# A change to a kernel

A Trainium2 kernel in raw Bass. Each change is traced through the code before it is run; then its result is given, and at the end why.

## The inputs

From the reference program:

~~~python
D_MODEL = 1024
BATCH = 1
SEQ = 256
DEPTH = 1
CTX_LEN = 256
GRID_W = 64
D_MIX = D_MODEL
ATTN_WIDTH = D_MIX // 2
SSM_WIDTH = D_MIX - ATTN_WIDTH
HEAD_DIM = 64
N_Q_HEADS = ATTN_WIDTH // HEAD_DIM
N_KV_HEADS = N_Q_HEADS // 4
KV_WIDTH = N_KV_HEADS * HEAD_DIM
Q_BLOCK = 128
ATTN_SCALE = HEAD_DIM ** -0.5
ROPE_THETA = 10000.0
ROPE_HALF = HEAD_DIM // 2
ROPE_FREQS = ROPE_HALF // 2
SSM_GROUP = 16
N_SSM_GROUPS = SSM_WIDTH // SSM_GROUP
SSM_STATE = 64
N_DIRS = 2
NORM_EPS = 1e-6
Q_END = ATTN_WIDTH
K_END = Q_END + KV_WIDTH
V_END = K_END + KV_WIDTH
GA_END = V_END + ATTN_WIDTH
U_END = GA_END + SSM_WIDTH
IN_WIDTH = U_END + SSM_WIDTH
kernel_name = 'hymba_gqa_s5_diffusion_layer'
~~~

The reference program's inputs, by name, type and shape:

~~~text
x: float32 [1, 256, 1024]
c: float32 [1, 1024]
ctx: float32 [1, 256, 1024]
c_ctx: float32 [1024]
w_ada: float32 [1, 1024, 3072]
b_ada: float32 [1, 3072]
pre_norm: float32 [1, 1024]
post_norm: float32 [1, 1024]
w_in: float32 [1, 1024, 2304]
q_norm: float32 [1, 64]
k_norm: float32 [1, 64]
ssm_lam_re: float32 [1, 2, 32, 64]
ssm_lam_im: float32 [1, 2, 32, 64]
ssm_log_dt: float32 [1, 2, 32]
ssm_b_re: float32 [1, 2, 32, 64, 16]
ssm_b_im: float32 [1, 2, 32, 64, 16]
ssm_c_re: float32 [1, 2, 32, 16, 64]
ssm_c_im: float32 [1, 2, 32, 16, 64]
ssm_d: float32 [1, 32, 16]
w_glu: float32 [1, 512, 512]
b_glu: float32 [1, 512]
w_out: float32 [1, 1024, 1024]
~~~

## The kernel

This version passes the check below. Parts that the changes do not touch are left out, as marked.

~~~python
from contextlib import ExitStack
import concourse.bass as bass
from concourse import mybir
ALU = mybir.AluOpType
ACT = mybir.ActivationFunctionType
F32 = mybir.dt.float32
F32R = mybir.dt.float32r
AX_X = mybir.AxisListType.X
P = 128
D = 1024
KT = D // P
S_LAT = 256
S_CTX = 256
TOK = S_CTX + S_LAT
HD = 64
NH = 8
NKV = 2
KEYT = TOK // P
EPS = 1e-6
G = 32
SP_ = 16
L = 8
NC = S_LAT // L
TAPS = L + 1
SEG = 4
NJ = NC // SEG
ROW = 2 * SEG * 2 * G
GW = G * SP_
SSM_N = 64
Q0, KV0, GA0, U0, GS0 = 0, 512, 768, 1280, 1792
BW = 256
BLK = KT * BW
SLOTS = 5
ADA = (0, 4, 1, 5, 2, 6, 3, 7)
STREAM = ([("ada", 0), ("ada", 4), ("u", 0), ("u", 1)] + [("ada", b) for b in ADA[2:]]
# ... lines 36 to 39 left out
SLOT = dict(zip(STREAM, (0, 1, 2, 3, 4, 0, 1, 4, 0, 1, 4, 0, 1, 2, 3, 4, 0, 1, 2, 3, 4, 0, 1, 2, 3, 4, 0, 1)))
BEFORE = {}
# ... lines 42 to 45 left out
def last_reader(key):
    kind, b = key
    if kind == "ada":
        return ("ada", ADA.index(b)) if b < 8 else ("gate", b - 8)
    return {"u": ("u", 3), "kv": ("kv", 3), "q": ("q", b), "ga": ("ga", 2 * b + 1),
            "gs": ("gs", 2 * b + 1), "T": ("y", 1), "glu": ("glu", 3)}[kind]
SPLIT = (("q", 0), ("q", 1), ("ga", 0), ("ga", 1), ("gs", 0), ("gs", 1))
USES = {}
RESULTS = {}
def _results():
    USES.clear()
    RESULTS.clear()
    def put(key, bank):
        USES[bank] = USES.get(bank, 0) + 1
        RESULTS[key] = (bank, USES[bank])
# ... lines 61 to 80 left out
    for n in range(2):
        put(("q", n), 5 + n)
    for n in range(4):
        put(("ga", n), (0, 1, 4, 7)[n])
    for n in range(4):
        put(("gs", n), (0, 1, 4, 7)[n])
    put(("kT", 0), 3)
    put(("qT", 0), 2)
    put(("qT", 1), 7)
    for n in range(2 * NH):
        put(("sc", n), 4 + n % 3)
        put(("pt", n), 2 + n % 2)
    for n in range(NH // 2):
        put(("o", n), 7)
    for kind, count in (("gate", 4), ("gb", 2), ("y", 2), ("yT", 2)):
        for n in range(count):
            put((kind, n), n % 2)
    for n in range(4):
        put(("glu", n), (0, 1, 6, 7)[n])
    for n in range(4):
        put(("out", n), (4, 5, 2, 3)[n])
_results()
BESIDE = [[("gate", 0), ("gate", 1)],
          [("gate", 2), ("gate", 3)], [], [], [], [], [("gb", 0)], [("gb", 1)], [("y", 0)], [], [("y", 1)]]
TWO_PI = 6.283185307179586
PI32 = 3.1415925
INV_2PI = 1.0 / TWO_PI
ROUND = 12582912.0
# ... lines 109 to 111 left out
MISC = 2
FIRST = {"cc": 2 * KT, "bias": 2 * KT, "pre": KT, "lam": 3 * G}
TABLES = {"quad": P, "id16": SP_, "d": 8, "bglu": 4, "rope": 4 * HD}
def bcast(ap, at, n):
    dims = [list(d) for d in ap.ap]
    dims.insert(at, [0, n])
    return bass.AP(ap.tensor, ap.offset, dims)
def columns(ap, widths):
    views, at = {}, 0
    for name, width in widths.items():
        views[name] = ap[:, at:at + width]
        at += width
    return views
def hymba_layer(nc, x, first_in, ctx_in, w_ada, b_ada_g, post, w_in, qk_norm, bc_in, w_glu, w_out,
                ident_in, tables_in, out):
    kernel_scratch = nc.dram_tensor("toeplitz_rows", [G, SP_, (2 * L - 1) * SP_], F32, kind="Internal")
    rows = kernel_scratch.ap()
    with ExitStack() as stack:
        def sb(name, *shape):
            return stack.enter_context(nc.sbuf_tensor(name, [P, *shape], F32))
        def sem(name):
            return stack.enter_context(nc.semaphore(name))
        def overlay(first, *rest):
            with nc.sbuf_tensor(first[0], [P, first[1]], first[2]) as under:
                pass
            return [under] + [stack.enter_context(nc.sbuf_tensor(name, [P, width], kind)) for name, width, kind in rest]
        ps = stack.enter_context(nc.psum_tensor("ps", [P, 8, 512], F32))
# ... lines 139 to 141 left out
        psi = sb("psi", 2, G, TAPS, SP_)
# ... lines 143 to 145 left out
        U = sb("U", G, 2 * NC)
# ... lines 147 to 149 left out
        V = sb("V", KEYT, NKV * HD)
        bc_mem = sb("bc_mem", 4, GW)
        bh = sb("bh", 2, GW + SP_)
# ... lines 153 to 160 left out
        ssq = sb("ssq", 40)
        rstd = sb("rstd", 40)
# ... lines 163 to 174 left out
        quad, id16, dcol, bglu, ropes = columns(tables, TABLES).values()
# ... lines 176 to 178 left out
        S = scan_mem[:, :].rearrange("p (j b s r g) -> p j b s r g", j=NJ, b=2, s=SEG, r=2)
# ... lines 180 to 196 left out
        merged = phi_mem[:, 0:2048].rearrange("p (k t) -> p k t", k=KT)
        hprev = phi_mem[:, 2048:4096].rearrange("p (c r g) -> p c r g", c=NC, r=2)
        PT = phi_mem[:, 4096:8192].rearrange("p (b h k t) -> p b h k t", b=2, h=2, k=KEYT)
        pool_t = pool_mem[:, 0:1024].rearrange("p (i n) -> p i n", i=2)
        m_rows = pool_mem[:, :].rearrange("p (g n) -> p g n", g=8)
        gate_m = bc_mem[:, 0:2, :].rearrange("p a b -> p (a b)")
        rot_b = gate_m[:, 0:640]
        post_b = bc_mem[:, 2:4, :].rearrange("p a b -> p (a b)")
        y_sb = hT_mem[:, 0:1024].rearrange("p (t g q) -> p t g q", g=8, t=L)
        yT = hT_mem[:, 1024:2048].rearrange("p (j t c) -> p j t c", j=4, t=L)
        gpost = hT_mem[:, 2048:3072]
        sig = hT_mem[:, 3072:4096].rearrange("p (i t c) -> p i t c", i=4, t=L)
        e_phi = kT[:, :].rearrange("p (t r g) -> p t r g", t=L, r=2)
# ... lines 210 to 216 left out
        skip = sb("skip", 8, SP_)
# ... lines 218 to 221 left out
        bank_drained = [sem(f"bank_drained{b}") for b in range(8)]
# ... lines 223 to 226 left out
        misc_loaded = sem("misc_loaded")
# ... lines 228 to 249 left out
        pool_consts = sem("pool_consts")
        psi_ready = sem("psi_ready")
        bblk_ready = sem("bblk_ready")
        skip_ready = sem("skip_ready")
        rows_written = sem("rows_written")
        ssqk_ready = sem("ssqk_ready")
        rstdqk_ready = sem("rstdqk_ready")
        w8_ready = sem("w8_ready")
        scan_step = sem("scan_step")
        carry_step = sem("carry_step")
        hprev_ready = sem("hprev_ready")
        qT_zeroed = sem("qT_zeroed")
        rot_ready = sem("rot_ready")
# ... lines 263 to 274 left out
        def filled(eng, key):
            bank, use = RESULTS[key]
            eng.wait_ge(bank_filled[bank], use)
            return bank
        def drained(eng, key):
            bank, use = RESULTS[key]
            eng.wait_ge(bank_drained[bank], use)
        def block_of(key):
            return ring[:, SLOT[key], :]
        def loaded(eng, key):
            eng.wait_ge(slot_loaded[SLOT[key]], LOADS[key])
        LOADS = {}
# ... lines 287 to 292 left out
        def _(sp):
            def cols(w, c0):
                return w.rearrange("(k p) n -> p k n", p=P)[:, :, c0:c0 + BW]
# ... lines 296 to 302 left out
            for key in STREAM:
# ... lines 304 to 313 left out
                if kind in sources:
                    w, c0 = sources[kind]
                    sp.dma_start(dst.rearrange("p (k n) -> p k n", k=KT), cols(w, c0 + b * BW)).then_inc(done, 16)
                elif kind == "glu":
                    sp.dma_start(dst.rearrange("p (k n) -> p k n", k=4),
# ... lines 319 to 339 left out
        def _(pool):
            steps = [0]
            def step(ins):
                steps[0] += 1
                ins.then_inc(pool_step, 1)
                return steps[0]
            pool.memset(silu_c[:, :, :], 0.0).then_inc(silu_zeroed, 1)
            pool.memset(mhalf[:, :], -0.5).then_inc(pool_consts, 1)
            pool.memset(bh[:, :, GW:GW + SP_], 0.0).then_inc(pool_consts, 1)
            pool.memset(pw[:, 0, 0, :], 1.0).then_inc(pool_consts, 1)
            pool.memset(pw[:, 0, 1, :], 0.0).then_inc(pool_consts, 1)
            pool.memset(qT[:, :, :], 0.0).then_inc(qT_zeroed, 1)
            def rsqrt(n0, n1, ready, count):
                s = step(pool.tensor_scalar(rstd[:, n0:n1], ssq[:, n0:n1], 1.0 / count, EPS, ALU.mult, ALU.add))
                pool.wait_ge(pool_step, s)
                pool.tensor_tensor(rstd[:, n0:n1], rstd[:, n0:n1], mhalf[:, 0:n1 - n0], ALU.pow).then_inc(ready, 1)
            pool.wait_ge(pool_consts, 4)
            for half in range(2):
# ... lines 358 to 364 left out
            def cmat(ap, g0):
                return bcast(ap[:, g0 * SP_:(g0 + 4) * SP_].rearrange("p (g q) -> p g q", g=4), 2, L)
            def power(r, g0):
                return bcast(e_psi[:, :, r, g0:g0 + 4].rearrange("p t g -> p g t"), 3, SP_)
            def spread_b():
                filled(pool, ("xT", KT - 1))
                s = step(pool.memset(b_blk[:, :, :, :], 0.0))
                pool.wait_ge(pool_step, s)
                for r in range(2):
                    for d in range(2):
                        pool.tensor_copy(b_blk[d * 64:(d + 1) * 64, r, :, d * SP_:(d + 1) * SP_],
                                         bh[d * 64:(d + 1) * 64, r, 0:GW].rearrange("p (g q) -> p g q", g=G))\
                            .then_inc(bblk_ready, 1)
                        pool.wait_ge(bblk_ready, 2 * r + d + 1)
# ... lines 379 to 394 left out
            pool.wait_ge(pool_step, steps[0])
            pool.tensor_copy(psi[:, 1, :, 0, :], neg_c[:, 1, :].rearrange("p (g q) -> p g q", g=G)).then_inc(psi_ready, 1)
            pool.wait_ge(psi_ready, 1)
            pool.dma_start(post_b, bass.AP(post.tensor, post.offset, [[0, P], [1, D]])).then_inc(post_loaded, 16)
            pool.wait_ge(misc_loaded, 16 * MISC)
            pool.tensor_tensor(skip[:, :, :], bcast(dcol[:, :], 2, SP_), bcast(id16[:, :], 1, 8), ALU.mult)\
                .then_inc(skip_ready, 1)
            pool.wait_ge(h_high_ready, 1)
            pool.tensor_tensor(h_low, hT[:, :, S_CTX:TOK], h_high.bitcast(F32), ALU.subtract).then_inc(h_low_ready, 1)
            for n, key in enumerate(SPLIT):
                if n == 4:
                    pool.wait_ge(ssqk_ready, 3)
                    rsqrt(4, 28, rstdqk_ready, HD)
                pool.wait_ge(w_high_ready, n + 1)
                pool.tensor_tensor(ring_low[SLOT[key]][:, :], block_of(key), w_high[n % 3].bitcast(F32), ALU.subtract)\
                    .then_inc(w_low_ready, 1)
            pool.wait_ge(hprev_ready, 8)
            pool.dma_start(brow, bass.AP(b_ada_g.tensor, b_ada_g.offset, [[0, P], [1, D]])).then_inc(brow_loaded, 16)
            for t in range(2):
# ... lines 414 to 416 left out
        def _(act):
            def load(dst, src, s):
                act.dma_start(dst, src).then_inc(s, 16)
# ... lines 420 to 429 left out
            for i in range(4):
                act.wait_ge(xc_loaded[i], 16)
                if i:
                    act.wait_ge(ssx_ready, i)
                act.activation(phi_mem[:, 0:1024], xc[:, i, :], ACT.Square, accum_out=ssq[:, i:i + 1]).then_inc(ssx_ready, 1)
            def copy_xT(k):
                bank = filled(act, ("xT", k))
                act.activation(hT[:, k, :], ps[:, bank, :], ACT.Copy).then_inc(bank_drained[bank], 1)
            def copy_ada(b):
                bank = filled(act, ("ada", b))
                if b >= 2:
                    filled(act, ("mT", b - 2))
                act.activation(m_ada[:, b % 2, :], ps[:, bank, 0:BW], ACT.Copy).then_inc(bank_drained[bank], 1)
            def copy_phi(n):
                for h in range(2):
                    bank = filled(act, ("phi", n, h))
                    act.activation(phi[:, 4 * n + 2 * h:4 * n + 2 * h + 2, :, :].rearrange("p g r n -> p (g r n)"),
                                   ps[:, bank, :], ACT.Copy).then_inc(bank_drained[bank], 1)
            act.wait_ge(ssx_ready, 4)
            copy_ada(0)
# ... lines 450 to 458 left out
            for t in range(4):
                bank = filled(act, ("u", t))
                act.activation(u_sb[:, :, t, :], ps[:, bank, :].rearrange("p (g q) -> p g q", g=G), ACT.Copy)\
                    .then_inc(bank_drained[bank], 1)
            copy_phi(3)
            for n in range(8):
                bank = filled(act, ("UT", n))
                v = ps[0:64, bank, :].rearrange("p (g c t) -> p t g c", g=4, t=2)
                act.activation(U[0:64, 4 * n:4 * n + 4, :], v[:, 0], ACT.Copy)
                act.activation(U[64:128, 4 * n:4 * n + 4, :], v[:, 1], ACT.Copy).then_inc(bank_drained[bank], 1)
            copy_phi(4)
            def copy_lags():
                for h in range(2):
                    bank = filled(act, ("M", h))
                    act.activation(m_rows[:, 4 * h:4 * h + 4, SP_:TAPS * SP_],
                                   ps[:, bank, :].rearrange("p (g n) -> p g n", g=4), ACT.Copy).then_inc(bank_drained[bank], 1)
            def copy_sums():
                act.wait_ge(w8_ready, 1)
                for n in range(8):
                    bank = filled(act, ("S", n))
                    r, g0 = n // 4, (n % 4) * 8
                    act.activation(S[:, :, :, :, r, g0:g0 + 8].rearrange("p j b s g -> p g (b s) j"),
                                   ps[:, bank, :].rearrange("p (g s j) -> p g s j", g=8, j=NJ), ACT.Copy)\
                        .then_inc(bank_drained[bank], 1)
            chain = [0]
            def act_chain(ins):
                chain[0] += 1
                ins.then_inc(act_step, 1)
                act.wait_ge(act_step, chain[0])
            def split(n):
                loaded(act, SPLIT[n])
                for key in ((("S", 6), ("S", 7)), (("kv", 3),), (("kv", 3),), (("q", 1),), (("q", 1),), (("ga", 1),))[n]:
                    filled(act, key)
                if n in (1, 2):
                    act.wait_ge(h_low_ready, 1)
                act.activation(w_high[n % 3], block_of(SPLIT[n]), ACT.Copy).then_inc(w_high_ready, 1)
            for n in range(4):
                if n == 3:
# ... lines 497 to 499 left out
                    filled(act, ("S", 7))
                    act.activation(h_high, hT[:, :, S_CTX:TOK], ACT.Copy).then_inc(h_high_ready, 1)
                    split(0)
                    copy_lags()
                bank = filled(act, ("kv", n))
                dst = kc_raw[:, n, :] if n < 2 else raw[:, n - 2, 512:640]
                act_chain(act.activation(dst, ps[:, bank, 0:P], ACT.Copy))
                act.activation(V[:, n, :], ps[:, bank, P:2 * P], ACT.Copy).then_inc(bank_drained[bank], 1)
                if n < 3:
                    copy_phi(5 + n)
            split(1)
            for n in range(4):
                for h in range(NKV):
# ... lines 513 to 515 left out
                    if (n, h) == (3, 1):
                        ins.then_inc(ssqk_ready, 1)
                    else:
                        act_chain(ins)
            split(2)
            for t in range(2):
                bank = filled(act, ("q", t))
                act.activation(raw[:, t, 0:512], ps[:, bank, :], ACT.Copy).then_inc(bank_drained[bank], 1)
            split(3)
            split(4)
            for gate, kind in ((ga, "ga"), (gs, "gs")):
                for n in range(4):
                    bank = filled(act, (kind, n))
                    act.activation(gate[:, n, :], ps[:, bank, 0:S_LAT], ACT.Silu).then_inc(bank_drained[bank], 1)
                    if kind == "ga" and n == 1:
                        split(5)
            bank = filled(act, ("kT", 0))
            act.activation(kT[:, :], ps[:, bank, :], ACT.Copy).then_inc(bank_drained[bank], 1)
            act.wait_ge(qT_zeroed, 1)
            for t in range(2):
                bank = filled(act, ("qT", t))
                for half in range(2):
                    rows_ = slice(64 * half, 64 * half + 64)
# ... lines 539 to 542 left out
                    else:
                        ins.then_inc(bank_drained[bank], 1)
            def copy_pt(n):
                bank = filled(act, ("pt", n))
                h, t = n // 2, n % 2
                if h >= 4:
                    act.wait_ge(bank_filled[7], RESULTS[("o", h // 2 - 2)][1])
                act.activation(PT[:, (h // 2) % 2, h % 2, :, t * P:(t + 1) * P],
                               ps[:, bank, :].rearrange("p (k t) -> p k t", k=KEYT), ACT.Copy).then_inc(bank_drained[bank], 1)
            def copy_gates(s):
                for kind, n in BESIDE[s]:
                    if kind == "gate":
                        bank = filled(act, ("gate", n))
                        if n == 0:
                            act.wait_ge(rot_ready, 6)
                        act.activation(gate_m[:, n * BW:(n + 1) * BW], ps[:, bank, 0:BW], ACT.Copy)\
                            .then_inc(bank_drained[bank], 1)
            copy_gates(0)
            for s in range(NH + 1):
                if s < NH:
                    for t in range(2):
                        n = 2 * s + t
                        bank = filled(act, ("sc", n))
                        act.wait_ge(max_ready, n + 1)
# ... lines 567 to 570 left out
                        act.activation(prob[:, n % 4, :], ps[:, bank, :], ACT.Exp, bias=nmax[:, n:n + 1],
                                       accum_out=rsum[:, n:n + 1]).then_inc(bank_drained[bank], 1)
                copy_gates(s + 1)
                if s >= 1:
                    copy_pt(2 * s - 2)
                    copy_pt(2 * s - 1)
            for h in range(2):
                bank = filled(act, ("y", h))
                act.activation(y_sb[:, :, 4 * h:4 * h + 4, :].rearrange("p t g q -> p g t q"), ps[:, bank, :].rearrange("p (g t q) -> p g t q", g=4, t=L),
                               ACT.Gelu_apprx_tanh).then_inc(bank_drained[bank], 1)
            for n in range(4):
                bank = filled(act, ("glu", n))
                act.activation(sig[:, n], ps[:, bank, 0:S_LAT].rearrange("p (t c) -> p t c", t=L), ACT.Sigmoid,
                               bias=bglu[:, n:n + 1]).then_inc(sig_ready, 1)
            for n in range(4):
                bank = filled(act, ("out", n))
                if n:
                    act.wait_ge(sso_ready, n)
                act.activation(sq_out[:, :], ps[:, bank, :], ACT.Square, accum_out=ssq[:, 28 + n:29 + n]).then_inc(sso_ready, 1)
        @block.vector
        def _(dve):
            steps = [0]
            def step(ins):
                steps[0] += 1
                ins.then_inc(dve_step, 1)
                return steps[0]
            def settle(s=None):
                dve.wait_ge(dve_step, steps[0] if s is None else s)
            tt = dve.tensor_tensor
            ts = dve.tensor_scalar
# ... lines 601 to 662 left out
            def double(tab, n):
                m = min(n, tab.shape[1] - 1 - n)
                t4 = [vt[:, i, 0:m * G].rearrange("p (e g) -> p e g", g=G) for i in range(4)]
                cmul(tab[:, n + 1:n + 1 + m, 0, :], tab[:, n + 1:n + 1 + m, 1, :], tab[:, 1:1 + m, 0, :], tab[:, 1:1 + m, 1, :],
                     bcast(tab[:, n, 0, :], 1, m), bcast(tab[:, n, 1, :], 1, m), t4)
                settle()
# ... lines 669 to 675 left out
            def gq(ap):
                return ap.rearrange("p (g q) -> p g q", g=G)
# ... lines 678 to 697 left out
            def ada_reduce(n):
                b = ADA[n]
                bank = filled(dve, ("mT", n))
                dve.tensor_reduce(red[:, b, :, :], ps[:, bank, 0:2 * P].rearrange("p (f j v) -> p f v j", f=2, j=4)[:, :, 0:2, :],
                                  AX_X, ALU.add).then_inc(bank_drained[bank], 1)
# ... lines 703 to 717 left out
            def discretise_b():
                tmp = [vt[:, i, :].rearrange("p (g q) -> p g q", g=G) for i in range(4)]
                dve.wait_ge(bc_loaded, 16)
                cmul(gq(bh[:, 0, 0:GW]), gq(bh[:, 1, 0:GW]), bcast(sm(20), 2, SP_), bcast(sm(21), 2, SP_),
                     gq(bc_mem[:, 0, :]), gq(bc_mem[:, 1, :]), tmp, last=bh_ready)
                dve.wait_ge(bh_ready, 1)
# ... lines 724 to 735 left out
            def as_matrix(m, re, im):
                step(dve.tensor_copy(m[:, 0, :], re))
                step(dve.tensor_copy(m[:, 2, :], im))
                step(ts(m[:, 1, :], im, -1.0, None, ALU.mult))
                settle()
# ... lines 741 to 751 left out
            def chunk(mat, b, prev, here, out_, signal, done):
                p_, q_ = prod[:, 0:4 * b, :], qsum[:, 0:2 * b, :]
                matv = bcast(mat[:, :, :].rearrange("p (o k) g -> p o (k g)", o=2), 1, b)
                pk = p_.rearrange("p (b k) g -> p k b g", k=2)
                tt(p_.rearrange("p (b o k) g -> p b o (k g)", b=b, o=2), matv,
                   bcast(prev.rearrange("p (b n) -> p b n", b=b), 2, 2), ALU.mult).then_inc(signal, 1)
                dve.wait_ge(signal, done + 1)
                tt(q_, pk[:, 0], pk[:, 1], ALU.add).then_inc(signal, 1)
                dve.wait_ge(signal, done + 2)
                tt(out_, here, q_.rearrange("p b g -> p (b g)"), ALU.add).then_inc(signal, 1)
            chunk(a4, nb, scan_mem[:, 0:ROW], scan_mem[:, ROW:2 * ROW], scan_mem[:, ROW:2 * ROW], scan_step, 0)
            with dve.Fori(1, NJ - 1) as j:
# ... lines 764 to 769 left out
            for m in range(2 * SEG - 2):
                b, sg = (m + 1) // SEG, (m + 1) % SEG
                if m:
                    dve.wait_ge(carry_step, 3 * m)
                chunk(a64, 1, before, flat(S[:, NJ - 1, b, sg]), flat(carry[:, m]), carry_step, 3 * m)
                before = flat(carry[:, m])
            dve.wait_ge(carry_step, 3 * (2 * SEG - 2))
            fixed = [0]
            def fix_up(part):
                r, stage = part // 3, part % 3
                hr, hi = (bcast(carry[:, SEG - 2:, x_, :], 1, NJ) for x_ in range(2))
                wr, wi = (bcast(w8[:, 0:NJ, x_, :], 2, SEG) for x_ in range(2))
                t1, t2 = S[:, :, 0, :, 0, :], S[:, :, 0, :, 1, :]
                hp = hprev.rearrange("p (s j) r g -> p j s r g", s=SEG)
                if stage == 0:
                    a, b = ((hr, hi), (hi, hr))[r]
                    if r == 1:
                        dve.wait_ge(hprev_ready, 4)
                    step(tt(t1, wr, a, ALU.mult))
                    fixed[0] = step(tt(t2, wi, b, ALU.mult))
                elif stage == 1:
                    settle(fixed[0])
                    fixed[0] = step(tt(t1, t1, t2, ALU.subtract if r == 0 else ALU.add))
                if stage:
                    d, j_first, j_rest, order = ((0, 0, slice(1, NJ), slice(None)),
                                                 (1, NJ - 1, slice(NJ - 2, None, -1), slice(None, None, -1)))[stage - 1]
                    settle(fixed[0])
                    h = slice(64 * d, 64 * d + 64)
                    dve.tensor_copy(hp[h, j_first, order, r, :], t1[h, 0]).then_inc(hprev_ready, 1)
                    tt(hp[h, j_rest, order, r, :], t1[h, 1:NJ], S[h, 0:NJ - 1, 1, :, r, :], ALU.add).then_inc(hprev_ready, 1)
            for t in range(2):
                drained(dve, ("q", t))
                sq = rot_a if t == 0 else rot_b
                step(tt(sq[:, 0:512], raw[:, t, 0:512], raw[:, t, 0:512], ALU.mult))
                settle()
                dve.tensor_reduce(ssq[:, 4 + 10 * t:12 + 10 * t], sq[:, 0:512].rearrange("p (h d) -> p h d", h=8), AX_X, ALU.add)\
                    .then_inc(ssqk_ready, 1)
            for part in range(6):
                fix_up(part)
            bank = filled(dve, ("M0", 0))
            dve.wait_ge(skip_ready, 1)
            tt(m_rows[:, :, 0:SP_], ps[:, bank, 0:8 * SP_].rearrange("p (g n) -> p g n", g=8), skip[:, :, :], ALU.add)\
                .then_inc(bank_drained[bank], 1)
            dve.wait_ge(misc_loaded, 16 * MISC)
            step(ts(gains[:, 0, :], gains[:, 0, :], float(HD) ** -0.5, None, ALU.mult))
            settle()
            dve.wait_ge(ssqk_ready, 3)
            dve.wait_ge(rstdqk_ready, 1)
            for t in range(2):
                k3 = kc_raw[:, t, :].rearrange("p (h d) -> p h d", h=NKV)
                step(tt(k3, k3, bcast(rstd[:, 24 + 2 * t:26 + 2 * t], 2, HD), ALU.mult))
                settle()
                tt(k3, k3, bcast(gains[:, 1, :], 1, NKV), ALU.mult).then_inc(rot_ready, 1)
            for t in range(2):
                h3 = raw[:, t, :].rearrange("p (h d) -> p h d", h=10)
# ... lines 825 to 837 left out
                settle()
                tt(raw[:, t, 0:512].rearrange("p (i half d) -> p half i d", half=2, d=HD),
                   rot_a[:, 0:512].rearrange("p (half i d) -> p half i d", half=2, d=HD),
                   rot_b[:, 0:512].rearrange("p (half i d) -> p half i d", half=2, d=HD), ALU.add).then_inc(rot_ready, 1)
                tt(raw[:, t, 512:640], rot_a[:, 512:640], rot_b[:, 512:640], ALU.add).then_inc(rot_ready, 1)
                dve.wait_ge(rot_ready, 4 + 2 * t)
            def norm(n):
                bank, use = RESULTS[("sc", n)]
                dve.wait_ge(bank_drained[bank], use)
                step(dve.reciprocal(rinv[:, n:n + 1], rsum[:, n:n + 1]))
                settle()
                ts(prob[:, n % 4, :], prob[:, n % 4, :], rinv[:, n:n + 1], None, ALU.mult).then_inc(prob_ready, 1)
            def merge_attn(i):
                bank = filled(dve, ("o", i))
                if i == 0:
                    for n in range(4):
                        drained(dve, ("ga", n))
                tt(merged[:, i, :], ps[:, bank, 0:S_LAT], ga[:, i, :], ALU.mult).then_inc(bank_drained[bank], 1)
            for s in range(NH + 2):
                if s < NH:
                    for t in range(2):
                        n = 2 * s + t
                        bank = filled(dve, ("sc", n))
                        dve.tensor_reduce(nmax[:, n:n + 1], ps[:, bank, :], AX_X, ALU.max, negate=True).then_inc(max_ready, 1)
                    norm(2 * s)
                    norm(2 * s + 1)
                for kind, h in BESIDE[s + 1]:
                    if kind == "gb":
# ... lines 866 to 868 left out
                        c = slice(512 * h, 512 * h + 512)
                        tt(gpost[:, c], ps[:, bank, :], brow[:, c], ALU.add).then_inc(bank_drained[bank], 1)
                        drained(dve, ("gb", h))
                        tt(gpost[:, c], gpost[:, c], post_b[:, c], ALU.mult).then_inc(gpost_ready, 1)
                if s >= 3 and s % 2 == 1:
                    merge_attn((s - 3) // 2)
            for h in range(2):
                bank = filled(dve, ("yT", h))
                dve.tensor_copy(yT[:, :, 4 * h:4 * h + 4, :].rearrange("p j t c -> p t j c"),
                                ps[:, bank, :].rearrange("p (t j c) -> p t j c", t=4, j=4)).then_inc(bank_drained[bank], 1)
            for n in range(4):
                drained(dve, ("gs", n))
# ... lines 881 to 906 left out
        def _(pe):
            mm = pe.matmul
            def free(key):
                bank, use = RESULTS[key]
                if use > 1:
                    pe.wait_ge(bank_drained[bank], use - 1)
                return bank
            def fill(ins, bank):
                ins.then_inc(bank_filled[bank], 1)
            def ada(n, key, b):
                bank = free(key)
                loaded(pe, ("ada", b))
                w = block_of(("ada", b)).rearrange("p (k n) -> p k n", k=KT)
                for k in range(KT):
                    j = k % 4
                    last = mm(ps[32 * j:32 * j + 32, bank, 0:BW], silu_c[:, k, :], w[:, k, :], start=k < 4, stop=k >= 4)
                fill(last, bank)
            def turn_ada(n):
                bank = free(("mT", n))
                drained(pe, ("ada", n))
                for f in range(2):
                    last = pe.transpose(ps[:, bank, f * P:(f + 1) * P], m_ada[:, n % 2, f * P:(f + 1) * P], ident[:, :])
                fill(last, bank)
            def turn_x(k):
                bank = free(("xT", k))
                for i in range(4):
                    if k == 0:
                        pe.wait_ge(xn_ready, i + 1)
                    last = pe.transpose(ps[:, bank, i * P:(i + 1) * P], xc[:, i, k * P:(k + 1) * P], ident[:, :])
                fill(last, bank)
            pe.wait_ge(ident_loaded, 16)
            pe.wait_ge(silu_ready, 1)
            def turn_phi(n):
                pe.wait_ge(phiT_ready, 2 * n + 2)
                for h in range(2):
                    bank = free(("phi", n, h))
                    for i in range(4):
                        g, r = 2 * h + i // 2, i % 2
                        last = pe.transpose(ps[:, bank, i * P:(i + 1) * P],
                                            phiT[:, n % 2, g, r].rearrange("p t q -> p (t q)"), ident[:, :])
                    fill(last, bank)
            def project_u(pair, b):
                if b == 0:
                    pe.wait_ge(h_ready, 4 * pair + 4)
                loaded(pe, ("u", b))
                w = block_of(("u", b)).rearrange("p (k n) -> p k n", k=KT)
                for t in range(4):
                    bank = free(("u", t)) if pair == 0 and b == 0 else RESULTS[("u", t)][0]
                    for k in (2 * pair, 2 * pair + 1):
                        last = mm(ps[:, bank, b * BW:(b + 1) * BW], hT[:, k, t::4], w[:, k, :],
                                  start=k == 0 and b == 0, stop=k == KT - 1 and b == 1)
                    if pair == 3 and b == 1:
                        fill(last, bank)
            def ada_block(n):
                ada(n, ("ada", n), ADA[n])
# ... lines 962 to 1002 left out
            def project(key, wkey, c0, off=0, done=True):
                bank, use = RESULTS[key]
                if off == 0:
                    free(key)
                loaded(pe, wkey)
                w = block_of(wkey).rearrange("p (k n) -> p k n", k=KT)
                for k in range(KT):
                    last = mm(ps[:, bank, off:off + BW], hT[:, k, c0:c0 + P], w[:, k, :], start=k == 0, stop=k == KT - 1)
                if done:
                    fill(last, bank)
# ... lines 1013 to 1049 left out
            def parts(wkey):
                n = SPLIT.index(wkey)
                high = w_high[n % 3].rearrange("p (k n) -> p k n", k=KT)
                low = ring_low[SLOT[wkey]][:, :].rearrange("p (k n) -> p k n", k=KT)
                return n, ((h_high, high), (h_low, high), (h_high, low))
            def wait_part(n, part):
                pe.wait_ge((w_high_ready, h_low_ready, w_low_ready)[part], (n + 1, 1, n + 1)[part])
            for b in range(2):
                n, products = parts(("q", b))
                for t in range(2):
                    bank = free(("q", t)) if b == 0 else RESULTS[("q", t)][0]
                    for part, (h, w) in enumerate(products):
                        if t == 0:
                            wait_part(n, part)
                        for k in range(KT):
                            last = mm(ps[:, bank, b * BW:(b + 1) * BW], h[:, k, t * P:(t + 1) * P], w[:, k, :],
# ... lines 1066 to 1068 left out
            for kind in ("ga", "gs"):
                for i in range(4):
# ... lines 1071 to 1073 left out
                    for part, (h, w) in enumerate(products):
                        if i % 2 == 0:
                            wait_part(n, part)
                        for k in range(KT):
                            last = mm(ps[:, bank, 0:S_LAT], w[:, k, c0:c0 + P], h[:, k, :],
                                      start=part == 0 and k == 0, stop=part == 2 and k == KT - 1)
                    fill(last, bank)
            bank = free(("kT", 0))
            pe.wait_ge(rot_ready, 2)
            for n in range(4):
                if n == 2:
                    pe.wait_ge(rot_ready, 6)
                src = kc_raw[:, n, :] if n < 2 else raw[:, n - 2, 512:640]
                last = pe.transpose(ps[:, bank, n * P:(n + 1) * P], src, ident[:, :])
# ... lines 1088 to 1093 left out
            def scores(n):
                h, t = n // 2, n % 2
                bank = free(("sc", n))
                if n == 0:
                    drained(pe, ("kT", 0))
                    drained(pe, ("qT", 0))
                    drained(pe, ("qT", 1))
                fill(mm(ps[:, bank, :], qT[:, h, t * P:(t + 1) * P], kT[:, :], start=True, stop=True), bank)
            def turn_probs(n):
                bank = free(("pt", n))
                pe.wait_ge(prob_ready, n + 1)
                for k in range(KEYT):
                    last = pe.transpose(ps[:, bank, k * P:(k + 1) * P], prob[:, n % 4, k * P:(k + 1) * P], ident[:, :])
                fill(last, bank)
            def attend(i):
                bank = free(("o", i))
                for n in range(4 * i, 4 * i + 4):
                    drained(pe, ("pt", n))
                kv = i // 2
                for k in range(KEYT):
                    for e in range(2):
                        last = mm(ps[64 * e:64 * e + 64, bank, 0:S_LAT], V[:, k, kv * HD:(kv + 1) * HD], PT[:, i % 2, e, k, :],
                                  start=k == 0, stop=k == KEYT - 1)
                fill(last, bank)
            def gate_rows(h):
                bank = free(("gb", h))
                if h == 0:
                    for n in range(4):
                        drained(pe, ("gate", n))
                    pe.wait_ge(misc_loaded, 16 * MISC)
                c = slice(512 * h, 512 * h + 512)
                fill(mm(ps[:, bank, :], quad[:, :], gate_m[:, c], start=True, stop=True), bank)
            def ssm_out(h):
                bank = free(("y", h))
                if h == 0:
                    pe.wait_ge(hprev_ready, 8)
                    loaded(pe, ("T", 0))
                    loaded(pe, ("T", 1))
                for i in range(4):
                    for part in range(3):
                        for j in range(4):
                            g = 8 * j + 4 * h + i
                            if part < 2:
                                a, b = hprev[:, :, part, g], psi[:, part, g, 1:TAPS, :]
                            else:
                                T = block_of(("T", g // 16)).rearrange("p (g n) -> p g n", g=16)
                                a, b = U[:, g, NC:2 * NC], T[:, g % 16, :]
                            last = mm(ps[32 * j:32 * j + 32, bank, i * P:(i + 1) * P], a, b, start=part == 0, stop=part == 2)
                fill(last, bank)
            def beside(s):
                for kind, n in BESIDE[s]:
                    if kind == "gate":
                        ada(n, ("gate", n), 8 + n)
                    elif kind == "gb":
                        gate_rows(n)
                    else:
                        ssm_out(n)
            beside(0)
            for s in range(NH + 2):
                if s < NH:
                    scores(2 * s)
                    scores(2 * s + 1)
                beside(s + 1)
                if 1 <= s <= NH:
# ... lines 1158 to 1203 left out
def kernel(x, c, ctx, c_ctx, w_ada, b_ada, pre_norm, post_norm, w_in, q_norm, k_norm,
# ... lines 1205 to 1213 left out
    def states(a):
        a = np.asarray(a)[0]
        return np.moveaxis(a, 2, 1).reshape(P, -1)
# ... lines 1217 to 1225 left out
    quad = np.zeros((P, P), f)
# ... lines 1227 to 1246 left out
    for name, a in arrays.items():
        arrays[name] = np.ascontiguousarray(a)
        args[name] = nc.dram_tensor(name, arrays[name].shape, F32, kind="ExternalInput").ap()
    args["out"] = nc.dram_tensor("out", (S_LAT, D), F32, kind="ExternalOutput").ap()
# ... lines 1251 to 1254 left out
~~~

## The check

Each version is built for the chip and then run in the instruction-level simulator with its race detector on. The run must end, and the outputs must be finite and agree with the reference within bounds. A version can fail by a data race, a semaphore race, a deadlock, NaN or inf, wrong values, a read of memory that it has not written, or a refusal by the build. The simulator fills memory that was never written with NaN and refuses most reads of bytes that still belong to an earlier tile.

## Change 1, to the kernel above

~~~diff
--- before.py
+++ after.py
@@ -84,6 +84,8 @@
         put(("ga", n), (0, 1, 4, 7)[n])
     for n in range(4):
         put(("gs", n), (0, 1, 4, 7)[n])
+    for n in range(4):
+        put(("gate", n), n % 2)
     put(("kT", 0), 3)
     put(("qT", 0), 2)
     put(("qT", 1), 7)
@@ -92,7 +94,7 @@
         put(("pt", n), 2 + n % 2)
     for n in range(NH // 2):
         put(("o", n), 7)
-    for kind, count in (("gate", 4), ("gb", 2), ("y", 2), ("yT", 2)):
+    for kind, count in (("gb", 2), ("y", 2), ("yT", 2)):
         for n in range(count):
             put((kind, n), n % 2)
     for n in range(4):
@@ -200,7 +202,7 @@
         pool_t = pool_mem[:, 0:1024].rearrange("p (i n) -> p i n", i=2)
         m_rows = pool_mem[:, :].rearrange("p (g n) -> p g n", g=8)
         gate_m = bc_mem[:, 0:2, :].rearrange("p a b -> p (a b)")
-        rot_b = gate_m[:, 0:640]
+        rot_b = bh[:, :, :].rearrange("p r n -> p (r n)")[:, 0:640]
         post_b = bc_mem[:, 2:4, :].rearrange("p a b -> p (a b)")
         y_sb = hT_mem[:, 0:1024].rearrange("p (t g q) -> p t g q", g=8, t=L)
         yT = hT_mem[:, 1024:2048].rearrange("p (j t c) -> p j t c", j=4, t=L)
@@ -402,7 +404,7 @@
             pool.wait_ge(h_high_ready, 1)
             pool.tensor_tensor(h_low, hT[:, :, S_CTX:TOK], h_high.bitcast(F32), ALU.subtract).then_inc(h_low_ready, 1)
             for n, key in enumerate(SPLIT):
-                if n == 4:
+                if n == 6:
                     pool.wait_ge(ssqk_ready, 3)
                     rsqrt(4, 28, rstdqk_ready, HD)
                 pool.wait_ge(w_high_ready, n + 1)
@@ -529,6 +531,15 @@
                     act.activation(gate[:, n, :], ps[:, bank, 0:S_LAT], ACT.Silu).then_inc(bank_drained[bank], 1)
                     if kind == "ga" and n == 1:
                         split(5)
+            def copy_gates(s):
+                for kind, n in BESIDE[s]:
+                    if kind == "gate":
+                        bank = filled(act, ("gate", n))
+                        if n == 0:
+                            act.wait_ge(carry_step, 3 * (2 * SEG - 2))
+                        act.activation(gate_m[:, n * BW:(n + 1) * BW], ps[:, bank, 0:BW], ACT.Copy)\
+                            .then_inc(bank_drained[bank], 1)
+            copy_gates(0)
             bank = filled(act, ("kT", 0))
             act.activation(kT[:, :], ps[:, bank, :], ACT.Copy).then_inc(bank_drained[bank], 1)
             act.wait_ge(qT_zeroed, 1)
@@ -549,15 +560,6 @@
                     act.wait_ge(bank_filled[7], RESULTS[("o", h // 2 - 2)][1])
                 act.activation(PT[:, (h // 2) % 2, h % 2, :, t * P:(t + 1) * P],
                                ps[:, bank, :].rearrange("p (k t) -> p k t", k=KEYT), ACT.Copy).then_inc(bank_drained[bank], 1)
-            def copy_gates(s):
-                for kind, n in BESIDE[s]:
-                    if kind == "gate":
-                        bank = filled(act, ("gate", n))
-                        if n == 0:
-                            act.wait_ge(rot_ready, 6)
-                        act.activation(gate_m[:, n * BW:(n + 1) * BW], ps[:, bank, 0:BW], ACT.Copy)\
-                            .then_inc(bank_drained[bank], 1)
-            copy_gates(0)
             for s in range(NH + 1):
                 if s < NH:
                     for t in range(2):
@@ -797,6 +799,10 @@
                     h = slice(64 * d, 64 * d + 64)
                     dve.tensor_copy(hp[h, j_first, order, r, :], t1[h, 0]).then_inc(hprev_ready, 1)
                     tt(hp[h, j_rest, order, r, :], t1[h, 1:NJ], S[h, 0:NJ - 1, 1, :, r, :], ALU.add).then_inc(hprev_ready, 1)
+            bank = filled(dve, ("M0", 0))
+            dve.wait_ge(skip_ready, 1)
+            tt(m_rows[:, :, 0:SP_], ps[:, bank, 0:8 * SP_].rearrange("p (g n) -> p g n", g=8), skip[:, :, :], ALU.add)\
+                .then_inc(bank_drained[bank], 1)
             for t in range(2):
                 drained(dve, ("q", t))
                 sq = rot_a if t == 0 else rot_b
@@ -806,10 +812,6 @@
                     .then_inc(ssqk_ready, 1)
             for part in range(6):
                 fix_up(part)
-            bank = filled(dve, ("M0", 0))
-            dve.wait_ge(skip_ready, 1)
-            tt(m_rows[:, :, 0:SP_], ps[:, bank, 0:8 * SP_].rearrange("p (g n) -> p g n", g=8), skip[:, :, :], ALU.add)\
-                .then_inc(bank_drained[bank], 1)
             dve.wait_ge(misc_loaded, 16 * MISC)
             step(ts(gains[:, 0, :], gains[:, 0, :], float(HD) ** -0.5, None, ALU.mult))
             settle()
@@ -1078,6 +1080,40 @@
                             last = mm(ps[:, bank, 0:S_LAT], w[:, k, c0:c0 + P], h[:, k, :],
                                       start=part == 0 and k == 0, stop=part == 2 and k == KT - 1)
                     fill(last, bank)
+            def gate_rows(h):
+                bank = free(("gb", h))
+                if h == 0:
+                    for n in range(4):
+                        drained(pe, ("gate", n))
+                    pe.wait_ge(misc_loaded, 16 * MISC)
+                c = slice(512 * h, 512 * h + 512)
+                fill(mm(ps[:, bank, :], quad[:, :], gate_m[:, c], start=True, stop=True), bank)
+            def ssm_out(h):
+                bank = free(("y", h))
+                if h == 0:
+                    pe.wait_ge(hprev_ready, 8)
+                    loaded(pe, ("T", 0))
+                    loaded(pe, ("T", 1))
+                for i in range(4):
+                    for part in range(3):
+                        for j in range(4):
+                            g = 8 * j + 4 * h + i
+                            if part < 2:
+                                a, b = hprev[:, :, part, g], psi[:, part, g, 1:TAPS, :]
+                            else:
+                                T = block_of(("T", g // 16)).rearrange("p (g n) -> p g n", g=16)
+                                a, b = U[:, g, NC:2 * NC], T[:, g % 16, :]
+                            last = mm(ps[32 * j:32 * j + 32, bank, i * P:(i + 1) * P], a, b, start=part == 0, stop=part == 2)
+                fill(last, bank)
+            def beside(s):
+                for kind, n in BESIDE[s]:
+                    if kind == "gate":
+                        ada(n, ("gate", n), 8 + n)
+                    elif kind == "gb":
+                        gate_rows(n)
+                    else:
+                        ssm_out(n)
+            beside(0)
             bank = free(("kT", 0))
             pe.wait_ge(rot_ready, 2)
             for n in range(4):
@@ -1115,40 +1151,6 @@
                         last = mm(ps[64 * e:64 * e + 64, bank, 0:S_LAT], V[:, k, kv * HD:(kv + 1) * HD], PT[:, i % 2, e, k, :],
                                   start=k == 0, stop=k == KEYT - 1)
                 fill(last, bank)
-            def gate_rows(h):
-                bank = free(("gb", h))
-                if h == 0:
-                    for n in range(4):
-                        drained(pe, ("gate", n))
-                    pe.wait_ge(misc_loaded, 16 * MISC)
-                c = slice(512 * h, 512 * h + 512)
-                fill(mm(ps[:, bank, :], quad[:, :], gate_m[:, c], start=True, stop=True), bank)
-            def ssm_out(h):
-                bank = free(("y", h))
-                if h == 0:
-                    pe.wait_ge(hprev_ready, 8)
-                    loaded(pe, ("T", 0))
-                    loaded(pe, ("T", 1))
-                for i in range(4):
-                    for part in range(3):
-                        for j in range(4):
-                            g = 8 * j + 4 * h + i
-                            if part < 2:
-                                a, b = hprev[:, :, part, g], psi[:, part, g, 1:TAPS, :]
-                            else:
-                                T = block_of(("T", g // 16)).rearrange("p (g n) -> p g n", g=16)
-                                a, b = U[:, g, NC:2 * NC], T[:, g % 16, :]
-                            last = mm(ps[32 * j:32 * j + 32, bank, i * P:(i + 1) * P], a, b, start=part == 0, stop=part == 2)
-                fill(last, bank)
-            def beside(s):
-                for kind, n in BESIDE[s]:
-                    if kind == "gate":
-                        ada(n, ("gate", n), 8 + n)
-                    elif kind == "gb":
-                        gate_rows(n)
-                    else:
-                        ssm_out(n)
-            beside(0)
             for s in range(NH + 2):
                 if s < NH:
                     scores(2 * s)
~~~

### Trace

1. Hunks in order.
 - `_results`: the four `put(("gate", n), n % 2)` calls move to just after `gs`; PSUM banks 0 and 1.
 - The later put loop loses `("gate", 4)`.
 - `rot_b` becomes the first 640 floats of `bh` instead of those of `gate_m`.
 - Pool: the condition guarding `wait_ge(ssqk_ready, 3)` and `rsqrt(4, 28, rstdqk_ready, HD)` becomes `n == 6`.
 - Act: `copy_gates` and `copy_gates(0)` move before the `kT` copy; the n == 0 wait becomes `carry_step >= 18` instead of `rot_ready >= 6`.
 - Vector: the `M0` add into `m_rows` moves ahead of the q-square loop.
 - PE: `gate_rows`, `ssm_out`, `beside` and `beside(0)` move ahead of the `kT` transposes.

2. Bank use counts. Between the new and old put positions lie kT (3), qT (2, 7), sc (4, 5, 6), pt (2, 3) and o (7). None is bank 0 or 1, so gate n keeps its use number, and so do gb, y and yT. Gate 0 follows gs 0 on bank 0; gate 1 follows gs 1 on bank 1. PE `free` waits for the gs drains, which Act issues before `copy_gates(0)`. Part of `_results` is left out, but it precedes these puts and is unaltered.

3. Size of the new `rot_b`. `bh` is [128, 2, 512 + 16], or 1056 floats per partition, and it is contiguous when r and n merge. A 640-wide slice fits, and it covers the first half and 112 floats of the second. The operands are SBUF fp32 on Vector, as before.

4. Does an earlier reader of `bh` meet the t == 1 square? Pool's `spread_b` reads `bh` and waits `bblk_ready` after each copy; Vector now waits `skip_ready`, which Pool raises later. Vector also waits `filled(dve, ("M0", 0))` before the loop, and `drained(("q", 0))` comes from Act after `copy_lags`, which waited for both M fills. The PE lines that form M and M0 are left out, so which operands they read is not shown. On the printed lines no unordered reader remains.

5. `gate_m` against its former contents. `discretise_b` reads `bc_mem[:, 0:2]` on Vector and waits for `bh_ready`. The carry loop runs m = 0..5, with three increments each: m = 0 reaches 3, m = 3 reaches 12, m = 5 reaches 18. The new Act wait `3 * (2 * SEG - 2)` is 18, so it can be met and it lies after the discretisation. The removed wait `rot_ready >= 6` guarded the old `rot_b`, which no longer shares these bytes.

6. `m_rows` moved earlier: is `pool_mem` still in use by Pool? Pool waits `pool_step` for all its steps before `psi_ready`, and `skip_ready` comes after that. The add waits on it, and the add's columns 0:16 are disjoint from the 16:144 of `copy_lags`. The position of M0 on PE is left out; it is not needed below.

7. Gates on PE and Act. `beside(0)` issues gates 0 and 1 only, after all gs products and before kT; Act copies them after its gs Silus and before its kT copy. Both queues hold the same order, so no cycle arises between the two. Gates 2 and 3 stay in `beside(1)` and `copy_gates(1)`.

8. Who raises `rstdqk_ready` now? `SPLIT = (("q", 0), ("q", 1), ("ga", 0), ("ga", 1), ("gs", 0), ("gs", 1))` has 6 entries. `for n, key in enumerate(SPLIT)` gives n = 0 first, 3 in the middle and 5 last. The guard `if n == 6` is never true. Formerly n = 4 emitted the wait, the `tensor_scalar` and the `ALU.pow` with `.then_inc(ready, 1)`. Now none of these three is built, and the diff adds no call after the loop.

9. Consequence. Vector finishes the q squares, `fix_up` and the gains scaling, passes `ssqk_ready >= 3`, then meets `dve.wait_ge(rstdqk_ready, 1)`. The count stays 0, since no other printed line increments that semaphore. Vector never reaches the `k3` products, so `rot_ready` stays 0; PE stops at `pe.wait_ge(rot_ready, 2)`, and Act stops at `filled(act, ("kT", 0))`. Pool passes its six splits and `hprev_ready >= 8`, and nothing there supplies the increment. The Trainium skill's hang page names an unsatisfiable semaphore wait as a usual kernel-level cause.

10. Could unwritten `rstd` be read first? Its readers are behind the same Vector wait, so they never start.

11. Weighing. The unreachable `n == 6` stops the run on every schedule. A race on `bh` would need readers in unseen lines and is only possible. The forecast is a hang at the Vector wait on `rstdqk_ready`.

Verdict before the run: it deadlocks (chance of passing: 3 in 100).

### Result

The version deadlocked.

~~~text
DeadlockException: Deadlock detected!
simulate(): machine quiescent with 46 timeline(s) still parked — deadlock:
  core 0 I-1066: parked on SemWait { wait: SyncWait { sync_type: semaphore, id: 157, ant_name: Some("rstdqk_ready"), wait_mode: sem_ge_imm, wait_value: Some(1), wait_reg: None }, receive_overhead_ns: 7 }
  core 0 I-133: parked on SemWait { wait: SyncWait { sync_type: semaphore, id: 105, ant_name: Some("bank_filled0"), wait_mode: sem_ge_imm, wait_value: Some(16), wait_reg: None }, receive_overhead_ns: 0 }
  core 0 I-2359: parked on SemWait { wait: SyncWait { sync_type: semaphore, id: 163, ant_name: Some("rot_ready"), wait_mode: sem_ge_imm, wait_value: Some(2), wait_reg: None }, receive_overhead_ns: 29 }
[cut]
~~~

## Trying a fix

Steps 8 and 9 found it. I-1066 is Vector at `rstdqk_ready` >= 1, I-2359 PE at `rot_ready` >= 2. I-133, `bank_filled0` >= 16, is likely a downstream wait for gate 2. The list is cut. The calls belong after the loop, where n == 6 pointed.

~~~diff
--- before.py
+++ after.py
@@ -405,10 +405,9 @@
             pool.tensor_tensor(h_low, hT[:, :, S_CTX:TOK], h_high.bitcast(F32), ALU.subtract).then_inc(h_low_ready, 1)
             for n, key in enumerate(SPLIT):
-                if n == 6:
-                    pool.wait_ge(ssqk_ready, 3)
-                    rsqrt(4, 28, rstdqk_ready, HD)
                 pool.wait_ge(w_high_ready, n + 1)
                 pool.tensor_tensor(ring_low[SLOT[key]][:, :], block_of(key), w_high[n % 3].bitcast(F32), ALU.subtract)\
                     .then_inc(w_low_ready, 1)
+            pool.wait_ge(ssqk_ready, 3)
+            rsqrt(4, 28, rstdqk_ready, HD)
             pool.wait_ge(hprev_ready, 8)
             pool.dma_start(brow, bass.AP(b_ada_g.tensor, b_ada_g.offset, [[0, P], [1, D]])).then_inc(brow_loaded, 16)
~~~

After its six splits Pool waits for three `ssqk_ready` increments, none of which depends on `rstdqk_ready`, then raises it once. Vector can then form the k products and release PE. The splits need nothing from this rsqrt, so no cycle appears. The rope stage now runs for the first time with `rot_b` on `bh`; a left-out view of those bytes, or a left-out reader, could still race. That risk is moderate. Chance of passing: 82 in 100.

The patched version passed the check.

The run bears out the missing increment: with the `rsqrt` call emitted once after the loop, the check passes, though the patched version was not run on a chip. The patch cures the fault and keeps the move. It gives up Pool's normalisation before the two `gs` subtractions; a guard `n == 4` would restore that. The pass shows no race on `bh` in the simulator. That I-133 waits for gate 2 rests on left-out lines and stays unproven.

## Why change 1 failed

A wait can pass only if instructions that are really emitted raise its semaphore far enough. The rule comes from the code: the Python guard decides at build time whether the call exists at all. Before the change, `if n == 4` was true once in the six trips, so the increment that Vector's wait needs before its reads of `rstd` was emitted.

A chip would hang too: the Trainium skill's page on debugging hangs lists unsatisfiable semaphore waits as a usual cause. Not run on a chip.

The trace in hindsight. The forecast was right. Steps 8 and 9 decided it and hold. Step 5 holds too: 18 is the full carry count.

Steps 2, 4 and 6 touched left-out lines and said so. The t == 1 square into `rot_b` stands before the wait at which Vector parked, but the rope stage stands after it, so only the patched version ran that stage on `bh`. It passed with the race detector on, which speaks against the race that step 11 called only possible.

To carry over. When a change moves work inside a loop by altering an index guard, count the loop's trips and confirm the guard can be true; then look for another increment of each semaphore that the guarded call raised.
